# A change to a kernel

A Trainium2 kernel in raw Bass. Each change is traced through the code before it is run; then its result is given, and at the end why.

## The inputs

From the reference program:

~~~python
D_MODEL = 1024
BATCH = 1
SEQ = 128
DEPTH = 2
DEC_BATCH = 1
DEC_SEQ = 256
PAST_LEN = 128
GRID_W = 64
N_EVEN = (DEPTH + 1) // 2
N_ODD = DEPTH // 2
LRU_WIDTH = D_MODEL // 2
LRU_HEADS = 8
LRU_BLOCK = LRU_WIDTH // LRU_HEADS
LRU_C = 8.0
LRU_CONV = 4
SC_WIDTH = D_MODEL // 2
SC_CONV = 3
IN_WIDTH = 2 * LRU_WIDTH + 3 * SC_WIDTH
N_HEADS = 16
HEAD_DIM = D_MODEL // N_HEADS
WIN_R = 8
WIN_C = 16
Q_BLOCK = 128
D_FF = 2816
N_EXPERTS = 8
TOP_K = 2
EPS = 1e-6
NEG_INF = -1e30
kernel_name = "hybrid_diffusion_rglru_shortconv_natten_moe_step"
~~~

The reference program's inputs, by name, type and shape:

~~~text
x_prompt: float32 [1, 128, 1024]
x_sample: float32 [1, 256, 1024]
state_lru: float32 [1, 1, 2, 512]
cache_k: float32 [1, 1, 16, 128, 64]
cache_v: float32 [1, 1, 16, 128, 64]
c: float32 [1, 1024]
c_ctx: float32 [1024]
norm1_g: float32 [2, 1024]
norm2_g: float32 [2, 1024]
w_mod: float32 [2, 1024, 6144]
b_mod: float32 [2, 6144]
w_in: float32 [1, 1024, 2560]
lru_conv_w: float32 [1, 4, 512]
lru_conv_b: float32 [1, 512]
lru_wa: float32 [1, 2, 8, 64, 64]
lru_ba: float32 [1, 2, 512]
lru_wx: float32 [1, 2, 8, 64, 64]
lru_bx: float32 [1, 2, 512]
lru_lam: float32 [1, 2, 512]
sc_conv_w: float32 [1, 3, 512]
sc_conv_b: float32 [1, 512]
w_out: float32 [1, 1024, 1024]
ffn_w_gate: float32 [1, 1024, 2816]
ffn_w_up: float32 [1, 1024, 2816]
ffn_w_down: float32 [1, 2816, 1024]
w_qkv: float32 [1, 1024, 3072]
w_o: float32 [1, 1024, 1024]
rpb: float32 [1, 16, 15, 31]
w_router: float32 [1, 1024, 8]
moe_w_gate: float32 [1, 8, 1024, 2816]
moe_w_up: float32 [1, 8, 1024, 2816]
moe_w_down: float32 [1, 8, 2816, 1024]
final_g: float32 [1024]
~~~

## The kernel

This version passes the check below. Parts that the changes do not touch are left out, as marked.

~~~python
from contextlib import ExitStack
import numpy as np
import concourse.bass as bass
from concourse import mybir
F32 = mybir.dt.float32
F32R = mybir.dt.float32r
I32 = mybir.dt.int32
U32 = mybir.dt.uint32
ALU = mybir.AluOpType
ACT = mybir.ActivationFunctionType
AX_X = mybir.AxisListType.X
P = 128
D = 1024
KC = D // P
T_PROMPT, T_SAMPLE = 128, 256
TILES = (T_PROMPT + T_SAMPLE) // P
GRID_W = 64
HEADS, HD = 16, 64
WIN_C, RPB_R, RPB_C = 16, 15, 31
LRU_W = 512
LC = LRU_W // P
LRU_C = 8.0
D_FF = 2816
SF = 256
WIDTH = [SF] * (D_FF // SF - 1) + [SF // 2] * 2
START = [sum(WIDTH[:j]) for j in range(len(WIDTH))]
STEPS = len(WIDTH)
PIECES = 4
EXPERTS = 8
EPS = 1e-6
NEG = -1e30
GAP = 2
W = T_PROMPT + GAP + T_SAMPLE
S0 = T_PROMPT + GAP
TOK = [0, S0, S0 + P]
SLOT = 6144
SLOTS = 3
UNIT = 2048
SPLIT = 2 * 2 * KC * 2 * SF
COL = {}
def columns():
    at = 0
    for name, n in (("c", 8), ("c_ctx", 8), ("norm1", 16),
                    ("norm2", 16), ("conv_w", 16), ("conv_b", 4), ("ba", 8), ("bx", 8), ("lam", 8),
                    ("sc_w", 12), ("sc_b", 4), ("state", 8)):
        COL[name] = at
        at += n
    return at
N_COLS = columns()
assert N_COLS <= P
MODS = 6 * D
GROUP = 4 * 256
SHIFT_SCALE = 2 * KC
C_ID, C_BEFORE, C_ONES, C_MASK, C_NEG, C_IOTA = 0, 128, 256, 384, 448, 512
C_TOKEN, C_EXP, C_ROW = C_IOTA + 384, C_IOTA + 387, C_IOTA + 395
N_CONST = C_ROW + 8
WORK = 18560
# ... lines 58 to 74 left out
def hybrid_step(nc, consts, x_prompt, x_sample, state_lru, cache_k, cache_v, c, c_ctx, norm1_g, norm2_g,
# ... lines 76 to 80 left out
    with ctx:
        def sb(name, shape, dt=F32):
            return ctx.enter_context(nc.sbuf_tensor(name, shape, dt))
        def sem(name):
            return ctx.enter_context(nc.semaphore(name))
        hn_rows = nc.dram_tensor("hn_rows", (P * TILES, D), F32, kind="Internal").ap()
        mod_rows = nc.dram_tensor("mod_rows", (2, 2 * MODS), F32, kind="Internal").ap()
        y_rows = nc.dram_tensor("y_rows", (EXPERTS * P * TILES + P, D), F32, kind="Internal").ap()
        ring = sb("ring", [P, SLOTS, SLOT])
        mod_extra = sb("mod_extra", [P, UNIT])
        k_sb = sb("k_sb", [P, N_CONST])
        vec_rows = sb("vec_rows", [P, 2, P])
# ... lines 93 to 98 left out
        stats = sb("stats", [P, 8, 4])
# ... lines 100 to 102 left out
        with ExitStack() as first:
            work = first.enter_context(nc.sbuf_tensor("work", [P, WORK], F32))
            xn = first.enter_context(nc.sbuf_tensor("xn", [P, KC * W], F32))
            hn_t = first.enter_context(nc.sbuf_tensor("hn_t", [P, KC, W], F32))
# ... lines 107 to 111 left out
        def at(off, *dims):
            n = int(np.prod(dims))
            v = work[:, off:off + n]
            if len(dims) == 2:
                v = v.rearrange("p (a b) -> p a b", a=dims[0])
            if len(dims) == 3:
                v = v.rearrange("p (a b c) -> p a b c", a=dims[0], b=dims[1])
            return v
        ident = k_sb[:, C_ID:C_ID + P]
        before = k_sb[:, C_BEFORE:C_BEFORE + P]
        ones = k_sb[:, C_ONES:C_ONES + P]
        xn_tok = xn[:, 0:TILES * D].rearrange("p (t d) -> p t d", t=TILES)
        y_t = xn[:, :].rearrange("p (c w) -> p c w", c=KC)
        PW = W + 3
# ... lines 126 to 145 left out
        bias = at(0, HEADS * 6, GRID_W)
        o = HEADS * 6 * GRID_W
        q_t = at(o, KC, W)
        kk_t = at(o + KC * W, KC, W)
        v_tok = at(o + 2 * KC * W, TILES, D)
        o += 2 * KC * W + TILES * D
        kc_t = at(o, KC, P)
        vc = at(o + D, D)
        s_buf = mod_extra[:, 0:768].rearrange("p (a b) -> p a b", a=2)
        p_buf = mod_extra[:, 768:1536].rearrange("p (a b) -> p a b", a=2)
# ... lines 156 to 162 left out
        def step_buffers(off):
            return at(off, SF), at(off + SF, SF), at(off + 2 * SF, 2, P)
# ... lines 165 to 193 left out
        ps = ctx.enter_context(nc.psum_tensor("ps", [P, 8, 512], F32))
        s_const, s_x, s_vec, s_bd, s_cache, s_bias, s_router = (sem("ld_" + n) for n in
            ("const", "x", "vec", "bd", "cache", "bias", "router"))
# ... lines 197 to 204 left out
        mod_used = sem("mod_used")
        vec_t, cols_ok, cond_ok = sem("vec_turned"), sem("cols_ok"), sem("cond_ok")
        mod_ok = sem("mod_ok")
        mod_copied, mod_bias_in, mod_row_ok, mod_stored, mod_in = (sem("mod_" + n) for n in
            ("copied", "bias_in", "row_ok", "stored", "rows_in"))
        gains_ok = sem("gains_ok")
        ssq_ok, std_ok, xn_ok = sem("ssq_ok"), sem("std_ok"), sem("xn_ok")
        var_ok = sem("var_ok")
        nt_done = sem("norm_turned")
        hn_dve, hn_act = sem("hn_dve"), sem("hn_act")
# ... lines 215 to 222 left out
        out_ps, res_ok = sem("mix_product"), sem("residual_ok")
# ... lines 224 to 229 left out
        qk_ps, qk_ok, v_ps, v_ok = sem("qk_ps"), sem("qk_ok"), sem("v_ps"), sem("v_ok")
# ... lines 231 to 246 left out
        qk_dve, ctx_d, ot_d, ffn_ps = sem("qk_dve_ok"), sem("ctx_dve_ok"), sem("o_t_dve"), sem("ffn_ps")
# ... lines 248 to 250 left out
        F_IN, F_OUT, F_FFN = 0, 5, 7
        F_QKV = F_FFN + STEPS
        F_O = F_QKV + 6
        F_MOE = F_O + 2
        n_dma = [1] * F_FFN + [2] * STEPS + [1] * (F_MOE - F_QKV)
        def slot_of(n):
            return n % SLOTS
        def filled(n):
            return 16 * sum(n_dma[m] for m in range(n + 1) if m % SLOTS == n % SLOTS)
        def frees(n):
            return n == F_OUT or n == F_O
        def last_use(n):
            if frees(n):
                return ring_free[slot_of(n)], sum(frees(m) for m in range(n + 1) if m % SLOTS == n % SLOTS)
            if n < F_OUT:
                return pj, first_item["xcvbg"[n]] + 4
            if F_FFN <= n < F_QKV:
                return lo_ok, PIECES * (n - F_FFN + 1)
            if F_QKV <= n < F_QKV + 4:
                return qk_ps, 4 * (n - F_QKV + 1)
            if F_QKV + 4 <= n < F_O:
                return v_ps, 3 * (n - F_QKV - 3)
            return out_ps, TILES * {F_OUT + 1: 1, F_O + 1: 3}[n]
        TURNS = STEPS // SLOTS
        BASE_FULL = [16 * sum(n_dma[m] for m in range(F_MOE) if m % SLOTS == s) for s in range(SLOTS)]
        def mod_slot(s):
            return mod_extra[:, :] if s == 3 else ring[:, s, 2 * UNIT:3 * UNIT]
        def slab(n):
            return ring[:, slot_of(n), 0:4096].rearrange("p (k f) -> p k f", k=KC)
        def gate_up_raw(s, j):
            return ring[:, s, 0:4096].rearrange("p (g x) -> p g x", g=2)[:, :, 0:KC * WIDTH[j]]\
                .rearrange("p g (k f) -> p g k f", k=KC)
        def down_raw(s, j):
            return ring[:, s, 4096:4096 + WIDTH[j] // P * D].rearrange("p (f d) -> p f d", d=D)
        def split_piece(j, s, part, n):
            k = slice(n * KC // PIECES, (n + 1) * KC // PIECES)
            return (gate_up_raw(s, j)[:, :, k, :],
                    split[:, j % 2, part, k, 0:2 * WIDTH[j]].rearrange("p k (g f) -> p g k f", g=2))
        def cols_of(j):
            return slice(START[j], START[j] + WIDTH[j])
        kview = "(k p) f -> p k f"
        IN_ORDER = [0, 3, 4, 2, 1]
        QKV_ORDER = [2, 3, 0, 1, 4, 5]
        MOD_SPLIT = [(0, 2), (2, 4), (4, 6), (6, 8), (8, 10), (10, 12)]
        items = []
        for g, (kind, eng) in enumerate((("x", "d"), ("c", "a"), ("gate", "a"), ("v", "d"), ("b", "a"), ("g", "a"))):
            for m in range(16 if kind == "gate" else 4):
# ... lines 298 to 300 left out
        for kind, m, eng in items:
# ... lines 302 to 304 left out
        for n, (kind, m, eng) in enumerate(items):
            first_item.setdefault(kind, n)
        PB = 6
        units = [(t, h) for t in (1, 2, 0) for h in range(HEADS)]
        def reverse(v):
            return v.rearrange("p (t q) -> p t q", t=2)[:, :, ::-1]
        def by_tile(v):
            return v.rearrange("p (t q) -> p t q", t=2)
        block = ctx.enter_context(nc.Block())
        @block.sync
        def _(sp):
            def fill(n, dst, src):
                if n >= SLOTS:
                    sp.wait_ge(*last_use(n - SLOTS))
                sp.dma_start(dst, src).then_inc(ring_full[slot_of(n)], 16)
            def mod_group(src, g, first):
                for s in range(4):
                    if not first:
                        sp.wait_ge(mod_used, g * 4 + (s - 3))
                    sp.dma_start(mod_slot(s).rearrange("p (k f) -> p k f", k=KC),
                                 src(s)).then_inc(mod_full[s], 16)
            w0, w1 = (w_mod[l].rearrange(kview, p=P) for l in range(2))
            mod_group(lambda s: w0[:, :, s * 256:(s + 1) * 256], 0, True)
            mod_group(lambda s: w0[:, :, (4 + s) * 256:(5 + s) * 256], 1, False)
            win = w_in[0].rearrange(kview, p=P)
            for f in range(5):
                g = IN_ORDER[f]
                fill(F_IN + f, slab(F_IN + f), win[:, :, g * 512:(g + 1) * 512])
                lo, hi = MOD_SPLIT[f + 1]
                wl, off = (w0, 0) if hi <= 6 else (w1, 6)
                with sp.Fori(lo, hi) as g:
                    mod_group(lambda s: wl[:, :, bass.ds(((g - off) * 4 + s) * 256, 256)], g, False)
# ... lines 337 to 370 left out
            def gate_up_fill(e, j):
                s = slot_of(F_MOE + j)
                for g, wt in enumerate((wge, wue)):
                    sp.dma_start(gate_up_raw(s, j)[:, g], wt[:, bass.ds(e, 1), :, cols_of(j)]
                                 .rearrange("p e k f -> p (e k) f")).then_inc(ring_full[s], 16)
            def down_fill(e, j):
                s = slot_of(F_FFN + j)
                sp.dma_start(down_raw(s, j), wde[:, bass.ds(e, 1), START[j] // P:(START[j] + WIDTH[j]) // P]
                             .rearrange("p e f d -> p (e f) d")).then_inc(down_full[s], 16)
# ... lines 380 to 418 left out
            def ordered(ins):
                n_chain[0] += 1
                ins.then_inc(chain_p, 1)
                pool.wait_ge(chain_p, n_chain[0])
# ... lines 423 to 429 left out
            def load_mod_bias(g):
                pool.dma_start(mod_bias, bias_rows[g * GROUP:(g + 1) * GROUP].partition_broadcast(2))\
                    .then_inc(mod_bias_in, 16)
            def load_mod_rows(a, b, count):
                pool.wait_ge(mod_stored, 16 * count)
                for g in range(2):
                    pool.dma_start(vec_rows[0:b - a, g, :],
                                   mod_rows[g, a * P:b * P].rearrange("(r p) -> r p", p=P)).then_inc(mod_in, 16)
# ... lines 438 to 459 left out
            def gather(k, col):
                table = (idx_a, idx_b)[k]
                pool.tensor_copy(idx_now[:, k:k + 1], table[:, col]).then_inc(idx_ok[k], 1)
            def gather_rows(k):
                pool.indirect_dma_start(
                    out=xg[k], out_offset=None, in_=hn_rows,
                    in_offset=bass.IndirectOffsetOnAxis(ap=idx_now[:, k:k + 1], axis=0),
                ).then_inc(gathered[k], 16)
# ... lines 468 to 488 left out
        def _(act):
            n_chain = [0]
            def ordered(ins):
                n_chain[0] += 1
                ins.then_inc(chain_a, 1)
                act.wait_ge(chain_a, n_chain[0])
# ... lines 495 to 523 left out
            act.activation(cond[:, :, 1], cols[:, COL["c"]:COL["c"] + 8], ACT.Silu).then_inc(cond_ok, 1)
            def mod_out(*groups):
                for g in groups:
                    if g:
                        act.wait_ge(mod_stored, 16 * g)
                    for hf in range(2):
                        act.wait_ge(mod_used, 4 * g + 2 * hf + 2)
                        act.activation(mod_row[:, 512 * hf:512 * hf + 512], ps[0:2, 6 + hf, :],
                                       ACT.Copy).then_inc(mod_copied, 1)
            def squares(n):
                if n == 0:
                    act.wait_ge(s_x, 32)
                else:
                    act.wait_ge(res_ok, n * TILES)
                for t in range(TILES):
                    act.activation(xn_tok[:, t, :], x[:, t, :], ACT.Square,
                                   accum_out=stats[:, n, t:t + 1]).then_inc(ssq_ok, 1)
            def norm(n):
                if n:
                    squares(n)
                act.wait_ge(var_ok, n + 1)
                act.activation(stats[:, n, 0:3], stats[:, n, 0:3], ACT.Sqrt).then_inc(std_ok, 1)
                if n == 4:
                    return
                act.wait_ge(gains_ok, n + 1)
                base = (n // 2) * 48 + (n % 2) * 24
                for ci in range(KC):
                    if ci % 2:
                        act.wait_ge(nt_done, n * KC + ci + 1)
                        for g, (lo, hi, plo) in enumerate(((0, T_PROMPT, 0), (S0, W, P))):
                            ins = act.activation(hn_t[:, ci, lo:hi], ps[:, ci, plo:plo + hi - lo], ACT.Identity,
                                                 bias=modv[:, base + ci, g:g + 1], scale=gains[:, ci, g:g + 1])
                        ins.then_inc(hn_act, 1)
            def gate_in(n):
                at_ = (n // 2) * MODS + (3 * (n % 2) + 2) * D
                if n:
                    act.wait_ge(res_ok, n * TILES)
                else:
                    act.wait_ge(mod_stored, 16 * (2 * MODS // GROUP))
                for g in range(2):
                    act.dma_start(gate_b[:, g, :], mod_rows[g, at_:at_ + D].partition_broadcast(P)).then_inc(gb_ok, 16)
            act.sem_inc(mod_copied, 2)
            squares(0)
            mod_out(0, 1)
            norm(0)
            act.wait_ge(lam_e, 1)
            act.activation(lamz, lamz, ACT.Exp).then_inc(lam_e, 1)
            mods_before = {"c": (2, 3), "gate": (4, 5), "g": (8, 9)}
            for n, (kind, m, eng) in enumerate(items):
                if eng != "a":
                    continue
# ... lines 575 to 591 left out
                if kind == "gate" and m == 15:
                    act.wait_ge(lam_ok, 1)
                    for d in range(2):
                        if d:
                            act.wait_ge(mix_ok, 1)
                        act.wait_ge(ev_a, [v for (s, v), it in zip(ev_n, items) if it[:2] == ("gate", 15)][0])
                        for ch in range(LC):
                            act.activation(dec[:, ch, :], gr[d][:, ch, :], ACT.Exp,
# ... lines 600 to 603 left out
                        ins.then_inc(tanh_ok, 1)
                        act.wait_ge(m_ok, d + 1)
                        act.activation(gr[d], gr[d], ACT.Sqrt).then_inc(root_ok, 1)
                        mod_out(6 + d)
            mod_out(10, 11)
            gate_in(0)
            act.wait_ge(zero_ok, 1)
            busy = [y_rows[(e * TILES + 1) * P:(e + 1) * TILES * P, :] for e in range(EXPERTS)]
# ... lines 612 to 616 left out
            def split_high(j, s):
                for n in range(PIECES):
                    raw, high = split_piece(j, s, 0, n)
                    act.activation(high, raw, ACT.Copy).then_inc(hi_ok, 1)
            def split_high_ffn(j):
                n = F_FFN + j
                act.wait_ge(ring_full[slot_of(n)], filled(n))
                split_high(j, slot_of(n))
            act.wait_ge(y_ok, 1)
            act.wait_ge(st_t, 1)
            split_high_ffn(0)
            split_high_ffn(1)
            norm(1)
            act.wait_ge(nt_done, 2 * KC)
            act.wait_ge(hn_dve, 2 * 4)
            act.wait_ge(hn_act, 2 * 4)
            for t in range(TILES):
                act.activation(hn_hi[:, :, TOK[t]:TOK[t] + P], hn_t[:, :, TOK[t]:TOK[t] + P],
                               ACT.Copy).then_inc(hx_hi, 1)
            gate_in(1)
            def silu(k, j, count, buf):
                act.wait_ge(gu_ready[k], count + 1)
                act.activation(buf[0][:, 0:WIDTH[j]], ps[:, 0, 0:WIDTH[j]], ACT.Silu).then_inc(silu_ok[k], 1)
            for j in range(STEPS):
# ... lines 641 to 646 left out
            for n in range(16):
                if n % 2:
                    act.wait_ge(qk_ps, n + 1)
                    m = n % 8
                    if n < 8:
                        act.activation(kk_t[:, m, :], ps[:, n % 6, 0:W], ACT.Copy).then_inc(qk_ok, 1)
                    else:
                        act.activation(q_t[:, m, 0:P], ps[:, n % 6, 0:P], ACT.Copy, scale=HD ** -0.5)
                        act.activation(by_tile(q_t[:, m, S0:W]), reverse(ps[:, n % 6, S0:W]), ACT.Copy,
                                       scale=HD ** -0.5).then_inc(qk_ok, 1)
            for n in range(6):
                if n % 2:
                    act.wait_ge(v_ps, n + 1)
                    f, t = n // 3, n % 3
                    act.activation(v_tok[:, t, f * 512:(f + 1) * 512], ps[:, n, :], ACT.Copy).then_inc(v_ok, 1)
            act.wait_ge(v_ok, 3)
            act.wait_ge(v_dve_ok, 3)
            act.dma_start(new_v[0, 0].rearrange("h s d -> s h d"),
                          v_tok[:, 0, :].rearrange("p (h d) -> p h d", h=HEADS)).then_inc(st_kv, 16)
            act.wait_ge(kt_ok, 1)
            act.dma_start(new_k[0, 0].rearrange("h s d -> s h d"),
# ... lines 668 to 714 left out
            def turned_in(k, count):
                act.wait_ge(xg_turned[k], count)
                for hf in range(2):
                    ins = act.activation(xg_hi[k][:, 4 * hf:4 * hf + 4, :],
                                         ps[:, 6 + hf, :].rearrange("p (a b) -> p a b", a=4), ACT.Copy)
                ins.then_inc(xgt_a[k], 1)
# ... lines 721 to 731 left out
                def split_ahead(j, of_round):
                    s = slot_of(F_MOE + j)
                    act.wait_ge(ring_full[s], of_round * (32 * TURNS) + (BASE_FULL[s] + 32 * (j // SLOTS + 1)))
                    split_high(j, s)
# ... lines 736 to 777 left out
        def _(dve):
            n_chain = [0]
            def ordered(ins):
                n_chain[0] += 1
                ins.then_inc(chain_d, 1)
                dve.wait_ge(chain_d, n_chain[0])
            def col(name, n):
                return cols[:, COL[name] + n:COL[name] + n + 1]
            def mod_columns(a, b, bank):
                dve.wait_ge(vec_t, 2 if a == 0 else 3)
                dve.tensor_copy(modv[:, a:b, :],
                                ps[:, bank, 0:2 * P].rearrange("p (g m) -> p m g", g=2)[:, 0:b - a, :]).then_inc(mod_ok, 1)
            def set_gains(n):
                base = (n // 2) * 48 + (n % 2) * 24 + 8
                name = ("norm1", "norm2")[n % 2]
                g0 = COL[name] + 8 * (n // 2)
                if n:
                    dve.wait_ge(hn_act, 4 * n)
                dve.scalar_tensor_tensor(out=gains[:, :, :], in0=modv[:, base:base + 8, :], scalar=1.0,
                                         in1=cols[:, g0:g0 + 8].unsqueeze(2).to_broadcast([P, 8, 2]),
                                         op0=ALU.add, op1=ALU.mult).then_inc(gains_ok, 1)
            def norm(n):
                if n < 4:
                    set_gains(n)
                dve.wait_ge(ssq_ok, TILES * (n + 1))
                st = stats[:, n, 0:3]
                dve.tensor_scalar(st, st, 1.0 / D, EPS, ALU.mult, ALU.add).then_inc(var_ok, 1)
                dve.wait_ge(std_ok, n + 1)
                ordered(dve.reciprocal(st, st))
                if n == 4:
                    return
                for t in range(TILES):
                    dve.tensor_scalar(xn_tok[:, t, :], x[:, t, :], stats[:, n, t:t + 1], None, ALU.mult).then_inc(xn_ok, 1)
                base = (n // 2) * 48 + (n % 2) * 24
                dve.wait_ge(gains_ok, n + 1)
                for ci in range(0, KC, 2):
                    dve.wait_ge(nt_done, n * KC + ci + 1)
                    for g, (lo, hi, plo) in enumerate(((0, T_PROMPT, 0), (S0, W, P))):
                        ins = dve.tensor_scalar(hn_t[:, ci, lo:hi], ps[:, ci, plo:plo + hi - lo],
                                                gains[:, ci, g:g + 1], modv[:, base + ci, g:g + 1], ALU.mult, ALU.add)
                    ins.then_inc(hn_dve, 1)
            def residual(n, bank):
                dve.wait_ge(gb_ok, 32 * (n + 1))
                for t in range(TILES):
                    dve.wait_ge(out_ps, n * TILES + t + 1)
                    for hf in range(2):
                        lo, hi = hf * 512, hf * 512 + 512
                        b = ps[:, bank(t, hf), :]
                        dve.tensor_tensor(b, b, gate_b[:, min(t, 1), lo:hi], ALU.mult).then_inc(chain_d, 1)
                        n_chain[0] += 1
                    dve.wait_ge(chain_d, n_chain[0])
                    for hf in range(2):
                        lo, hi = hf * 512, hf * 512 + 512
                        ins = dve.tensor_tensor(x[:, t, lo:hi], x[:, t, lo:hi], ps[:, bank(t, hf), :], ALU.add)
                        if hf == 0:
                            n_chain[0] += 1
                            ins.then_inc(chain_d, 1)
                        else:
                            ins.then_inc(res_ok, 1)
            dve.wait_ge(vec_t, 1)
            dve.tensor_copy(cols[:, 0:N_COLS], ps[:, 0, 0:N_COLS]).then_inc(cols_ok, 1)
            dve.wait_ge(cols_ok, 1)
            lam = cols[:, COL["lam"]:COL["lam"] + 2 * LC]
            ordered(dve.scalar_tensor_tensor(out=lamz, in0=lam, scalar=-1.0, in1=lam, op0=ALU.mult, op1=ALU.min))
            dve.tensor_scalar(lamp, lam, -1.0, 0.0, ALU.mult, ALU.max).then_inc(lam_e, 1)
            mod_columns(0, SHIFT_SCALE, 6)
            dve.wait_ge(mod_ok, 1)
            dve.wait_ge(s_x, 32)
            norm(0)
            dve.wait_ge(lam_e, 2)
# ... lines 848 to 920 left out
            dve.tensor_copy(st_rows[0:8, :], ps[0:8, 7, 0:P]).then_inc(st_r, 1)
            def split_low(j, s, count, pieces):
                for n in pieces:
                    raw, high = split_piece(j, s, 0, n)
                    _, low = split_piece(j, s, 1, n)
                    dve.wait_ge(hi_ok, count + (n + 1))
                    dve.tensor_tensor(low, raw, high.bitcast(F32), ALU.subtract).then_inc(lo_ok, 1)
            def split_low_ffn(j, pieces):
                split_low(j, slot_of(F_FFN + j), PIECES * j, pieces)
            for j in range(2):
                split_low_ffn(j, range(PIECES))
            mod_columns(SHIFT_SCALE, 96, 6)
            residual(0, lambda t, hf: 3 * hf + t)
            dve.wait_ge(mod_ok, 2)
            norm(1)
            dve.wait_ge(nt_done, 2 * KC)
            for t in range(TILES):
                tok = slice(TOK[t], TOK[t] + P)
                dve.wait_ge(hx_hi, t + 1)
                dve.tensor_tensor(hn_lo[:, :, tok], hn_t[:, :, tok], hn_hi[:, :, tok].bitcast(F32),
                                  ALU.subtract).then_inc(hx_lo, 1)
            def hidden(k, j, count, buf):
                w = WIDTH[j]
                dve.wait_ge(silu_ok[k], count + 1)
                dve.tensor_tensor(buf[1][:, 0:w], buf[0][:, 0:w], ps[:, 0, w:2 * w], ALU.mult).then_inc(h_ok[k], 1)
            def hidden_turned(k, j, count, buf):
                w = WIDTH[j]
                dve.wait_ge(h_turned[k], count + 1)
                dve.tensor_copy(buf[2][:, 0:w // P, :], ps[:, 1, 0:w].rearrange("p (f t) -> p f t", t=P))\
                    .then_inc(ht_ok[k], 1)
# ... lines 951 to 956 left out
                    hidden_turned(k, j, j, ffn_buf)
                    if ahead:
                        split_low_ffn(j + 2, range(PIECES // 2, PIECES))
            residual(1, lambda t, hf: 2 + 2 * t + hf)
            norm(2)
            for n in range(0, 16, 2):
                dve.wait_ge(qk_ps, n + 1)
                m = n % 8
                if n < 8:
                    dve.tensor_copy(kk_t[:, m, :], ps[:, n % 6, 0:W]).then_inc(qk_dve, 1)
                else:
                    dve.tensor_scalar(q_t[:, m, 0:P], ps[:, n % 6, 0:P], HD ** -0.5, None, ALU.mult)
                    dve.tensor_scalar(by_tile(q_t[:, m, S0:W]), reverse(ps[:, n % 6, S0:W]), HD ** -0.5, None,
                                      ALU.mult).then_inc(qk_dve, 1)
            dve.wait_ge(kt_ps, 1)
            dve.tensor_copy(k_out, ps[:, 6:8, :].rearrange("p a b -> p (a b)")).then_inc(kt_ok, 1)
            for n in range(0, 6, 2):
                dve.wait_ge(v_ps, n + 1)
                f, t = n // 3, n % 3
                dve.tensor_copy(v_tok[:, t, f * 512:(f + 1) * 512], ps[:, n, :]).then_inc(v_dve_ok, 1)
            dve.wait_ge(ctx_t, 1)
            dve.tensor_copy(kc_t[:, 0:4, :], ps[:, 6, :].rearrange("p (a b) -> p a b", a=4)).then_inc(ctx_d, 1)
            dve.wait_ge(bias_ok, 1)
            for u, (t, h) in enumerate(units):
# ... lines 981 to 1077 left out
            def turned_in(k, count):
                dve.wait_ge(xgt_a[k], count)
                for hf in range(2):
                    c_ = slice(4 * hf, 4 * hf + 4)
                    ins = dve.tensor_tensor(xg_lo[k][:, c_, :], ps[:, 6 + hf, :].rearrange("p (a b) -> p a b", a=4),
                                            xg_hi[k][:, c_, :].bitcast(F32), ALU.subtract)
                ins.then_inc(xgt_d[k], 1)
# ... lines 1085 to 1090 left out
                def split_ahead(j, of_round, pieces):
                    split_low(j, slot_of(F_MOE + j), of_round * (PIECES * STEPS) + PIECES * (STEPS + j), pieces)
# ... lines 1093 to 1124 left out
            for t in range(TILES):
# ... lines 1126 to 1129 left out
                ordered(dve.tensor_tensor(a, a, gate_b[:, min(t, 1), :], ALU.mult))
                dve.tensor_tensor(x[:, t, :], x[:, t, :], a, ALU.add).then_inc(res_ok, 1)
            dve.wait_ge(res_ok, 4 * TILES)
            norm(4)
            dve.wait_ge(s_fin, 16)
# ... lines 1135 to 1138 left out
        def _(pe):
            def turn(dst, src):
                return pe.transpose(dst, src, ident[0:src.shape[0], 0:src.shape[0]])
            def norm(n):
                pe.wait_ge(xn_ok, TILES * (n + 1))
                for ci in range(KC):
                    for t in range(TILES):
                        ins = turn(ps[:, ci, t * P:(t + 1) * P], xn_tok[:, t, ci * P:(ci + 1) * P])
                    ins.then_inc(nt_done, 1)
            def hn_ready(n):
                pe.wait_ge(hn_dve, 4 * (n + 1))
                pe.wait_ge(hn_act, 4 * (n + 1))
            def mod_groups(lo, hi):
                with pe.Fori(lo, hi) as g:
                    for s in range(4):
                        if s % 2 == 0:
                            pe.wait_ge(mod_copied, g * 2 + (s // 2 + 1))
                        pe.wait_ge(mod_full[s], g * 16 + 16)
                        wt = mod_slot(s).rearrange("p (k f) -> p k f", k=KC)
                        for k in range(KC):
                            ins = pe.matmul(ps[0:2, 6 + s // 2, (s % 2) * 256:(s % 2 + 1) * 256], cond[:, k, :],
                                            wt[:, k, :], start=(k == 0), stop=(k == KC - 1))
                        ins.then_inc(mod_used, 1)
            def turn_mod_rows(n_rows, count):
                pe.wait_ge(mod_in, count)
                for g in range(2):
                    ins = turn(ps[:, 6, g * P:g * P + n_rows], vec_rows[0:n_rows, g, :])
                ins.then_inc(vec_t, 1)
            def full(n):
                pe.wait_ge(ring_full[slot_of(n)], filled(n))
            pe.wait_ge(s_const, 16)
            pe.wait_ge(s_vec, 16 * 12)
            turn(ps[:, 0, 0:N_COLS], vec_rows[0:N_COLS, 0, :]).then_inc(vec_t, 1)
            pe.wait_ge(cond_ok, 2)
            mod_groups(0, 2)
            turn_mod_rows(SHIFT_SCALE, 32)
            pe.wait_ge(mod_ok, 1)
            norm(0)
            hn_ready(0)
            pe.wait_ge(gap_ok, 3)
            fill_n = {"x": 0, "c": 1, "v": 2, "b": 3, "g": 4}
            after = {"x": (2, 4), "c": (4, 6), "v": (6, 8), "b": (8, 10), "g": (10, 12)}
            for n, (kind, m, eng) in enumerate(items):
                if n >= PB:
                    pe.wait_ge(*ev_n[n - PB])
                if kind == "gate":
                    if n == first_item["gate"]:
                        pe.wait_ge(s_bd, 16 * 8)
                    pe.wait_ge(xc_ok, m % 4 + 1)
                    pe.matmul(ps[:, n % PB, 0:W], bd[:, m, :], xc[:, m % 4, :], start=True, stop=True).then_inc(pj, 1)
                    continue
                f = fill_n[kind]
# ... lines 1191 to 1194 left out
                                    start=(k == 0), stop=(k == KC - 1))
                ins.then_inc(pj, 1)
                if m == 3:
                    mod_groups(*after[kind])
            def product(n_sub, base_fill, lhs, bank):
                for f in range(2):
                    n = base_fill + f
                    full(n)
                    for t in range(TILES):
                        for k in range(KC):
                            ins = pe.matmul(ps[:, bank(t, f), :], lhs[:, k, TOK[t]:TOK[t] + P], slab(n)[:, k, :],
                                            start=(k == 0), stop=(k == KC - 1))
                        if f == 1:
                            ins.then_inc(out_ps, 1)
                    if f == 0:
                        ins.then_inc(ring_free[slot_of(n)], 1)
                        if n == F_OUT:
                            turn_mod_rows(96 - SHIFT_SCALE, 64)
            pe.wait_ge(ev_a, ev_n[-1][1])
            pe.wait_ge(st_ok, 2)
            pe.wait_ge(mod_copied, 2 + 2 * (2 * MODS // GROUP))
            turn(ps[0:8, 7, 0:P], st8).then_inc(st_t, 1)
            pe.wait_ge(y_ok, 1)
            product(0, F_OUT, y_t, lambda t, f: 3 * f + t)
            def gate_up(j, hi, lo, k):
                w = WIDTH[j]
                for c_ in range(KC):
                    for n, (xt, part) in enumerate(((hi, 0), (hi, 1), (lo, 0))):
                        ins = pe.matmul(ps[:, 0, 0:2 * w], xt(c_), split[:, j % 2, part, c_, 0:2 * w],
                                        start=(c_ == 0 and n == 0), stop=(c_ == KC - 1 and n == 2))
                ins.then_inc(gu_ready[k], 1)
            def turn_hidden(k, j, count, buf):
                pe.wait_ge(h_ok[k], count + 1)
                for f in range(WIDTH[j] // P):
                    ins = turn(ps[:, 1, f * P:(f + 1) * P], buf[1][:, f * P:(f + 1) * P])
                ins.then_inc(h_turned[k], 1)
            def down(s, j, k, count, buf):
                pe.wait_ge(ht_ok[k], count + 1)
                last = WIDTH[j] // P - 1
                for f in range(last + 1):
                    for hf in range(2):
                        ins = pe.matmul(ps[:, 2 + 2 * k + hf, :], buf[2][:, f, :],
                                        down_raw(s, j)[:, f, hf * 512:(hf + 1) * 512],
                                        start=(j == 0 and f == 0), stop=(j == STEPS - 1 and f == last))
                return ins
# ... lines 1240 to 1299 left out
            for u in range(n_units + 2):
                if u < n_units:
# ... lines 1302 to 1304 left out
                        pe.wait_ge(s_ok, 2 * (u - 1))
                    q = q_t[r:r + 64, ci, TOK[t]:TOK[t] + P]
                    if t:
                        pe.matmul(ps[:, u % 2, 0:256], q, kk_t[r:r + 64, ci, S0:W], start=True, stop=True)
                        ins = pe.matmul(ps[:, u % 2, 256:384], q, kc_t[r:r + 64, ci, :], start=True, stop=True)
                    else:
                        ins = pe.matmul(ps[:, u % 2, 0:P], q, kk_t[r:r + 64, ci, 0:P], start=True, stop=True)
                    ins.then_inc(sc_ps, 1)
# ... lines 1313 to 1376 left out
            def turn_gathered(k, count):
                pe.wait_ge(gathered[k], count)
                for c_ in range(KC):
                    ins = turn(ps[:, 6 + c_ // 4, (c_ % 4) * P:(c_ % 4 + 1) * P], xg[k][:, c_ * P:(c_ + 1) * P])
                ins.then_inc(xg_turned[k], 1)
# ... lines 1382 to 1424 left out
_INS = ['x_prompt', 'x_sample', 'state_lru', 'cache_k', 'cache_v', 'c', 'c_ctx', 'norm1_g', 'norm2_g', 'w_mod', 'b_mod',
# ... lines 1426 to 1428 left out
_OUTS = [(1, 128, 1024), (1, 256, 1024), (1, 1, 2, 512), (1, 1, 16, 128, 64), (1, 1, 16, 128, 64)]
def kernel(**inputs):
# ... lines 1431 to 1434 left out
    args = [nc.dram_tensor("shape_constants_dram", (P, N_CONST), F32, kind="ExternalInput").ap()]
    for name in _INS:
        a = np.ascontiguousarray(inputs[name])
        arrays[f"in_{name}_dram"] = a
        args.append(nc.dram_tensor(f"in_{name}_dram", a.shape, mybir.dt.from_np(a.dtype), kind="ExternalInput").ap())
    for i, shape in enumerate(_OUTS):
        args.append(nc.dram_tensor(f"out_{i}_dram", shape, F32, kind="ExternalOutput").ap())
# ... lines 1442 to 1445 left out
~~~

## The check

Each version is built for the chip and then run in the instruction-level simulator with its race detector on. The run must end, and the outputs must be finite and agree with the reference within bounds. A version can fail by a data race, a semaphore race, a deadlock, NaN or inf, wrong values, a read of memory that it has not written, or a refusal by the build. The simulator fills memory that was never written with NaN and refuses most reads of bytes that still belong to an earlier tile.

## Change 1, to the kernel above

~~~diff
--- before.py
+++ after.py
@@ -146,10 +146,10 @@
         bias = at(0, HEADS * 6, GRID_W)
         o = HEADS * 6 * GRID_W
         q_t = at(o, KC, W)
-        kk_t = at(o + KC * W, KC, W)
-        v_tok = at(o + 2 * KC * W, TILES, D)
+        kk_t = at(o + KC * W, KC, W + P)
+        kc_t = kk_t[:, :, W:W + P]
+        v_tok = at(o + 2 * KC * W + D, TILES, D)
         o += 2 * KC * W + TILES * D
-        kc_t = at(o, KC, P)
         vc = at(o + D, D)
         s_buf = mod_extra[:, 0:768].rearrange("p (a b) -> p a b", a=2)
         p_buf = mod_extra[:, 768:1536].rearrange("p (a b) -> p a b", a=2)
@@ -208,7 +208,8 @@
         mod_copied, mod_bias_in, mod_row_ok, mod_stored, mod_in = (sem("mod_" + n) for n in
             ("copied", "bias_in", "row_ok", "stored", "rows_in"))
         gains_ok = sem("gains_ok")
-        ssq_ok, std_ok, xn_ok = sem("ssq_ok"), sem("std_ok"), sem("xn_ok")
+        ssq_ok, std_ok, rms_ok = sem("ssq_ok"), sem("std_ok"), sem("rms_ok")
+        xn_ok, xn_act = sem("xn_ok"), sem("xn_act_ok")
         var_ok = sem("var_ok")
         nt_done = sem("norm_turned")
         hn_dve, hn_act = sem("hn_dve"), sem("hn_act")
@@ -291,7 +292,7 @@
         kview = "(k p) f -> p k f"
         IN_ORDER = [0, 3, 4, 2, 1]
         QKV_ORDER = [2, 3, 0, 1, 4, 5]
-        MOD_SPLIT = [(0, 2), (2, 4), (4, 6), (6, 8), (8, 10), (10, 12)]
+        MOD_SPLIT = {"x": (4, 6), "c": (6, 8), "v": (8, 10), "b": (10, 12), "g": ()}
         items = []
         for g, (kind, eng) in enumerate((("x", "d"), ("c", "a"), ("gate", "a"), ("v", "d"), ("b", "a"), ("g", "a"))):
             for m in range(16 if kind == "gate" else 4):
@@ -325,12 +326,15 @@
                                  src(s)).then_inc(mod_full[s], 16)
             w0, w1 = (w_mod[l].rearrange(kview, p=P) for l in range(2))
             mod_group(lambda s: w0[:, :, s * 256:(s + 1) * 256], 0, True)
-            mod_group(lambda s: w0[:, :, (4 + s) * 256:(5 + s) * 256], 1, False)
+            with sp.Fori(1, 4) as g:
+                mod_group(lambda s: w0[:, :, bass.ds((g * 4 + s) * 256, 256)], g, False)
             win = w_in[0].rearrange(kview, p=P)
             for f in range(5):
                 g = IN_ORDER[f]
                 fill(F_IN + f, slab(F_IN + f), win[:, :, g * 512:(g + 1) * 512])
-                lo, hi = MOD_SPLIT[f + 1]
+                if not MOD_SPLIT["xcvbg"[f]]:
+                    continue
+                lo, hi = MOD_SPLIT["xcvbg"[f]]
                 wl, off = (w0, 0) if hi <= 6 else (w1, 6)
                 with sp.Fori(lo, hi) as g:
                     mod_group(lambda s: wl[:, :, bass.ds(((g - off) * 4 + s) * 256, 256)], g, False)
@@ -531,11 +535,11 @@
                         act.activation(mod_row[:, 512 * hf:512 * hf + 512], ps[0:2, 6 + hf, :],
                                        ACT.Copy).then_inc(mod_copied, 1)
             def squares(n):
-                if n == 0:
-                    act.wait_ge(s_x, 32)
-                else:
-                    act.wait_ge(res_ok, n * TILES)
                 for t in range(TILES):
+                    if n == 0:
+                        act.wait_ge(s_x, 32)
+                    else:
+                        act.wait_ge(res_ok, (n - 1) * TILES + t + 1)
                     act.activation(xn_tok[:, t, :], x[:, t, :], ACT.Square,
                                    accum_out=stats[:, n, t:t + 1]).then_inc(ssq_ok, 1)
             def norm(n):
@@ -545,6 +549,10 @@
                 act.activation(stats[:, n, 0:3], stats[:, n, 0:3], ACT.Sqrt).then_inc(std_ok, 1)
                 if n == 4:
                     return
+                act.wait_ge(rms_ok, n + 1)
+                act.activation(xn_tok[:, 1, :], x[:, 1, :], ACT.Copy, scale=stats[:, n, 1:2]).then_inc(xn_act, 1)
+                if n == 0:
+                    mod_out(3)
                 act.wait_ge(gains_ok, n + 1)
                 base = (n // 2) * 48 + (n % 2) * 24
                 for ci in range(KC):
@@ -564,11 +572,11 @@
                     act.dma_start(gate_b[:, g, :], mod_rows[g, at_:at_ + D].partition_broadcast(P)).then_inc(gb_ok, 16)
             act.sem_inc(mod_copied, 2)
             squares(0)
-            mod_out(0, 1)
+            mod_out(0, 1, 2)
             norm(0)
             act.wait_ge(lam_e, 1)
             act.activation(lamz, lamz, ACT.Exp).then_inc(lam_e, 1)
-            mods_before = {"c": (2, 3), "gate": (4, 5), "g": (8, 9)}
+            mods_before = {"c": (4, 5), "gate": (6, 7), "g": (10, 11)}
             for n, (kind, m, eng) in enumerate(items):
                 if eng != "a":
                     continue
@@ -604,8 +612,7 @@
                         ins.then_inc(tanh_ok, 1)
                         act.wait_ge(m_ok, d + 1)
                         act.activation(gr[d], gr[d], ACT.Sqrt).then_inc(root_ok, 1)
-                        mod_out(6 + d)
-            mod_out(10, 11)
+                        mod_out(8 + d)
             gate_in(0)
             act.wait_ge(zero_ok, 1)
             busy = [y_rows[(e * TILES + 1) * P:(e + 1) * TILES * P, :] for e in range(EXPERTS)]
@@ -625,7 +632,6 @@
             act.wait_ge(y_ok, 1)
             act.wait_ge(st_t, 1)
             split_high_ffn(0)
-            split_high_ffn(1)
             norm(1)
             act.wait_ge(nt_done, 2 * KC)
             act.wait_ge(hn_dve, 2 * 4)
@@ -633,6 +639,7 @@
             for t in range(TILES):
                 act.activation(hn_hi[:, :, TOK[t]:TOK[t] + P], hn_t[:, :, TOK[t]:TOK[t] + P],
                                ACT.Copy).then_inc(hx_hi, 1)
+            split_high_ffn(1)
             gate_in(1)
             def silu(k, j, count, buf):
                 act.wait_ge(gu_ready[k], count + 1)
@@ -649,7 +656,7 @@
                     act.wait_ge(qk_ps, n + 1)
                     m = n % 8
                     if n < 8:
-                        act.activation(kk_t[:, m, :], ps[:, n % 6, 0:W], ACT.Copy).then_inc(qk_ok, 1)
+                        act.activation(kk_t[:, m, 0:W], ps[:, n % 6, 0:W], ACT.Copy).then_inc(qk_ok, 1)
                     else:
                         act.activation(q_t[:, m, 0:P], ps[:, n % 6, 0:P], ACT.Copy, scale=HD ** -0.5)
                         act.activation(by_tile(q_t[:, m, S0:W]), reverse(ps[:, n % 6, S0:W]), ACT.Copy,
@@ -803,10 +810,11 @@
                 st = stats[:, n, 0:3]
                 dve.tensor_scalar(st, st, 1.0 / D, EPS, ALU.mult, ALU.add).then_inc(var_ok, 1)
                 dve.wait_ge(std_ok, n + 1)
-                ordered(dve.reciprocal(st, st))
+                dve.reciprocal(st, st).then_inc(rms_ok, 1)
+                dve.wait_ge(rms_ok, n + 1)
                 if n == 4:
                     return
-                for t in range(TILES):
+                for t in (0, 2):
                     dve.tensor_scalar(xn_tok[:, t, :], x[:, t, :], stats[:, n, t:t + 1], None, ALU.mult).then_inc(xn_ok, 1)
                 base = (n // 2) * 48 + (n % 2) * 24
                 dve.wait_ge(gains_ok, n + 1)
@@ -816,9 +824,9 @@
                         ins = dve.tensor_scalar(hn_t[:, ci, lo:hi], ps[:, ci, plo:plo + hi - lo],
                                                 gains[:, ci, g:g + 1], modv[:, base + ci, g:g + 1], ALU.mult, ALU.add)
                     ins.then_inc(hn_dve, 1)
-            def residual(n, bank):
+            def residual(n, bank, tiles=range(TILES)):
                 dve.wait_ge(gb_ok, 32 * (n + 1))
-                for t in range(TILES):
+                for t in tiles:
                     dve.wait_ge(out_ps, n * TILES + t + 1)
                     for hf in range(2):
                         lo, hi = hf * 512, hf * 512 + 512
@@ -840,7 +848,7 @@
             lam = cols[:, COL["lam"]:COL["lam"] + 2 * LC]
             ordered(dve.scalar_tensor_tensor(out=lamz, in0=lam, scalar=-1.0, in1=lam, op0=ALU.mult, op1=ALU.min))
             dve.tensor_scalar(lamp, lam, -1.0, 0.0, ALU.mult, ALU.max).then_inc(lam_e, 1)
-            mod_columns(0, SHIFT_SCALE, 6)
+            mod_columns(0, SHIFT_SCALE, 0)
             dve.wait_ge(mod_ok, 1)
             dve.wait_ge(s_x, 32)
             norm(0)
@@ -927,8 +935,7 @@
                     dve.tensor_tensor(low, raw, high.bitcast(F32), ALU.subtract).then_inc(lo_ok, 1)
             def split_low_ffn(j, pieces):
                 split_low(j, slot_of(F_FFN + j), PIECES * j, pieces)
-            for j in range(2):
-                split_low_ffn(j, range(PIECES))
+            split_low_ffn(0, range(PIECES))
             mod_columns(SHIFT_SCALE, 96, 6)
             residual(0, lambda t, hf: 3 * hf + t)
             dve.wait_ge(mod_ok, 2)
@@ -939,6 +946,7 @@
                 dve.wait_ge(hx_hi, t + 1)
                 dve.tensor_tensor(hn_lo[:, :, tok], hn_t[:, :, tok], hn_hi[:, :, tok].bitcast(F32),
                                   ALU.subtract).then_inc(hx_lo, 1)
+            split_low_ffn(1, range(PIECES))
             def hidden(k, j, count, buf):
                 w = WIDTH[j]
                 dve.wait_ge(silu_ok[k], count + 1)
@@ -957,13 +965,15 @@
                     hidden_turned(k, j, j, ffn_buf)
                     if ahead:
                         split_low_ffn(j + 2, range(PIECES // 2, PIECES))
-            residual(1, lambda t, hf: 2 + 2 * t + hf)
+                    if j == STEPS - 1 and k:
+                        residual(1, lambda t, hf: 2 + 2 * t + hf, (k - 1,))
+            residual(1, lambda t, hf: 2 + 2 * t + hf, (TILES - 1,))
             norm(2)
             for n in range(0, 16, 2):
                 dve.wait_ge(qk_ps, n + 1)
                 m = n % 8
                 if n < 8:
-                    dve.tensor_copy(kk_t[:, m, :], ps[:, n % 6, 0:W]).then_inc(qk_dve, 1)
+                    dve.tensor_copy(kk_t[:, m, 0:W], ps[:, n % 6, 0:W]).then_inc(qk_dve, 1)
                 else:
                     dve.tensor_scalar(q_t[:, m, 0:P], ps[:, n % 6, 0:P], HD ** -0.5, None, ALU.mult)
                     dve.tensor_scalar(by_tile(q_t[:, m, S0:W]), reverse(ps[:, n % 6, S0:W]), HD ** -0.5, None,
@@ -1140,11 +1150,15 @@
             def turn(dst, src):
                 return pe.transpose(dst, src, ident[0:src.shape[0], 0:src.shape[0]])
             def norm(n):
-                pe.wait_ge(xn_ok, TILES * (n + 1))
-                for ci in range(KC):
-                    for t in range(TILES):
+                for t in range(TILES):
+                    if t == 1:
+                        pe.wait_ge(xn_act, n + 1)
+                    else:
+                        pe.wait_ge(xn_ok, 2 * n + 1 + t // 2)
+                    for ci in range(KC):
                         ins = turn(ps[:, ci, t * P:(t + 1) * P], xn_tok[:, t, ci * P:(ci + 1) * P])
-                    ins.then_inc(nt_done, 1)
+                        if t == TILES - 1:
+                            ins.then_inc(nt_done, 1)
             def hn_ready(n):
                 pe.wait_ge(hn_dve, 4 * (n + 1))
                 pe.wait_ge(hn_act, 4 * (n + 1))
@@ -1159,10 +1173,10 @@
                             ins = pe.matmul(ps[0:2, 6 + s // 2, (s % 2) * 256:(s % 2 + 1) * 256], cond[:, k, :],
                                             wt[:, k, :], start=(k == 0), stop=(k == KC - 1))
                         ins.then_inc(mod_used, 1)
-            def turn_mod_rows(n_rows, count):
+            def turn_mod_rows(n_rows, count, bank):
                 pe.wait_ge(mod_in, count)
                 for g in range(2):
-                    ins = turn(ps[:, 6, g * P:g * P + n_rows], vec_rows[0:n_rows, g, :])
+                    ins = turn(ps[:, bank, g * P:g * P + n_rows], vec_rows[0:n_rows, g, :])
                 ins.then_inc(vec_t, 1)
             def full(n):
                 pe.wait_ge(ring_full[slot_of(n)], filled(n))
@@ -1170,14 +1184,14 @@
             pe.wait_ge(s_vec, 16 * 12)
             turn(ps[:, 0, 0:N_COLS], vec_rows[0:N_COLS, 0, :]).then_inc(vec_t, 1)
             pe.wait_ge(cond_ok, 2)
-            mod_groups(0, 2)
-            turn_mod_rows(SHIFT_SCALE, 32)
+            mod_groups(0, 3)
+            turn_mod_rows(SHIFT_SCALE, 32, 0)
+            mod_groups(3, 4)
             pe.wait_ge(mod_ok, 1)
             norm(0)
             hn_ready(0)
             pe.wait_ge(gap_ok, 3)
             fill_n = {"x": 0, "c": 1, "v": 2, "b": 3, "g": 4}
-            after = {"x": (2, 4), "c": (4, 6), "v": (6, 8), "b": (8, 10), "g": (10, 12)}
             for n, (kind, m, eng) in enumerate(items):
                 if n >= PB:
                     pe.wait_ge(*ev_n[n - PB])
@@ -1195,7 +1209,8 @@
                                     start=(k == 0), stop=(k == KC - 1))
                 ins.then_inc(pj, 1)
                 if m == 3:
-                    mod_groups(*after[kind])
+                    if MOD_SPLIT[kind]:
+                        mod_groups(*MOD_SPLIT[kind])
             def product(n_sub, base_fill, lhs, bank):
                 for f in range(2):
                     n = base_fill + f
@@ -1209,7 +1224,7 @@
                     if f == 0:
                         ins.then_inc(ring_free[slot_of(n)], 1)
                         if n == F_OUT:
-                            turn_mod_rows(96 - SHIFT_SCALE, 64)
+                            turn_mod_rows(96 - SHIFT_SCALE, 64, 6)
             pe.wait_ge(ev_a, ev_n[-1][1])
             pe.wait_ge(st_ok, 2)
             pe.wait_ge(mod_copied, 2 + 2 * (2 * MODS // GROUP))
@@ -1305,8 +1320,7 @@
                         pe.wait_ge(s_ok, 2 * (u - 1))
                     q = q_t[r:r + 64, ci, TOK[t]:TOK[t] + P]
                     if t:
-                        pe.matmul(ps[:, u % 2, 0:256], q, kk_t[r:r + 64, ci, S0:W], start=True, stop=True)
-                        ins = pe.matmul(ps[:, u % 2, 256:384], q, kc_t[r:r + 64, ci, :], start=True, stop=True)
+                        ins = pe.matmul(ps[:, u % 2, 0:384], q, kk_t[r:r + 64, ci, S0:W + P], start=True, stop=True)
                     else:
                         ins = pe.matmul(ps[:, u % 2, 0:P], q, kk_t[r:r + 64, ci, 0:P], start=True, stop=True)
                     ins.then_inc(sc_ps, 1)
~~~

### Trace

1. Hunks in order.
- Layout: `kk_t` becomes KC x (W + P), `kc_t` is its tail, `v_tok` moves.
- Semaphores: `rms_ok` and `xn_act` are new.
- `MOD_SPLIT` becomes a dict; SP loads mod groups 1 to 3 before the first slab.
- ACT: `squares` waits per tile; `norm` scales tile 1 itself and calls `mod_out(3)` at n == 0; the `mod_out` schedule shifts by two groups; `split_high_ffn(1)` moves; the kk copy is bounded by 0:W.
- DVE: the reciprocal increments `rms_ok`; tiles 0 and 2 only; `residual` takes tiles; `mod_columns` reads bank 0; `split_low_ffn(1)` moves; `residual(1)` is spread over the last FFN step.
- PE: `norm` is tile-outer; `turn_mod_rows` takes a bank; mod groups run 0-2, turn, 3; one 384-column score matmul.

2. Layout. W = 386, so `kk_t` is 8*514 = 4112 columns, from o+3088 to o+7200. `v_tok` starts at o + 2*3088 + 1024 = o+7200 and ends at o+10272. `vc` is at o+9248+1024 = o+10272. There is no overlap, and the end, 6144+11296 = 17440, is inside WORK = 18560.

3. Score matmul. `kk_t[r:r + 64, ci, S0:W + P]` is columns 130 to 514, which is 384: 256 sample keys, then 128 context keys. That is the order of the two old products. The output is 384 fp32 in one bank, within the 512 limit. The context half is written under the name `kc_t`, for instance by `dve.tensor_copy(kc_t[:, 0:4, :], ...)`. The PE waits before the units are left out; the old second product read the same data.

4. Mod loads. SP waits `mod_used >= g*4 + (s-3)`. For g=1, s=0 this is 1; for g=3, s=3 it is 12; for g=11, s=0 it is 41. Each says that the previous group in that slot is consumed. The source for g=3, s=3 is columns 3840 to 4096 of w0. Then x takes (4,6) from w0, c (6,8) from w1 with off 6, v (8,10), b (10,12). PE uses the same dict after m == 3, so the orders agree.

5. Can the mod chain lock? PE group 2 needs `mod_copied` 5 and 6: two from `sem_inc` plus four from `mod_out(0, 1)`. Group 3 needs 7 and 8, which `mod_out(2)` supplies. ACT's `mod_out(2)` needs `mod_stored` 32 and `mod_used` 10 and 12, and PE reaches 12 in `mod_groups(0, 3)`. The later ones shift uniformly: (4,5) before c, (6,7) before gate, 8+d at gate 15, (10,11) before g. No cycle shows. The Pool stream that stores the rows is left out.

6. Bank 0 for the turned rows. The earlier contents of bank 0 were copied by DVE before `cols_ok`; PE passes `cond_ok` 2, which follows the ACT work on `cols`. After the turn, PE waits `mod_ok` 1 before `norm(0)` writes bank 0. That closes bank 0.

7. Banks 6 and 7 in `norm(0)`: is group 3 copied out before the transposes land there? Group 3 is written by `pe.matmul(ps[0:2, 6 + s // 2, ...])`, so it lies in partitions 0:2 of banks 6 and 7. Its reader is `mod_out(3)`: `act.activation(mod_row[...], ps[0:2, 6 + hf, :], ...)`.
On ACT the order is: sqrt with `std_ok`; wait `rms_ok` 1; the tile 1 copy with `xn_act`; then `mod_out(3)`, which first waits `mod_stored` 48.
On PE the order is: `mod_groups(3, 4)`; wait `mod_ok` 1; `norm(0)`. At t=0 it waits `xn_ok` 1 and transposes into `ps[:, ci, 0:P]` for ci = 0..7, banks 6 and 7 included. `xn_ok` comes from DVE after `rms_ok`, with no dependence on `mod_copied` 9 or 10. At t=1 it waits `xn_act` 1, which is incremented before `mod_out(3)` begins. At t=2 it waits `xn_ok` 2, again from DVE.
`mod_ok` 1 comes from the shift and scale columns of groups 0 and 1 and says nothing of group 3. The first PE wait that covers `mod_out(3)` is `hn_ready(0)`, after all the transposes.
So the PE write of banks 6 and 7 and the ACT read of the same bytes in partitions 0:2 are unordered. In the old code `mod_out(0, 1)` preceded `std_ok`, and `std_ok` led to `xn_ok`, which gave the order. The PSUM page says that a TensorE write against a ScalarE read in one bank and quadrant is a collision even without shared bytes. Here the bytes are shared too, and group 3 can be lost before it is copied.

8. The scaled copy on ACT. Its scale is a [P,1] fp32 SBUF operand; the ScalarE page lists per-partition pointers for scale. `stats` is final at `rms_ok`. The earlier write of `xn_tok[:, 1, :]` by `squares` is complete, since `ssq_ok` led to `var_ok`, which ACT waits on. This closes.

9. `squares(1)` per tile: what does it overwrite? `xn_tok` and `y_t` are both views of `xn`. `squares(1)` at t=0 waits only `res_ok` 1 and writes columns 0 to 1023, which are chunks 0, 1 and most of 2 of `y_t` (386 columns each, all tokens). `res_ok` 1 follows `out_ps` 1, which `product(0, F_OUT, y_t, ...)` increments after t=0 of f=1. PE then still reads `y_t` for t=1 and t=2, chunks 0 to 2 included. The old wait was for `res_ok` 3, hence `out_ps` 3, the end of the reads. The new wait leaves ACT's write unordered with those reads: a second race.

10. The rest, briefly. `res_ok` counts 3(n-1)+t+1 match tile order. `residual(1)` for tile k-1 waits `out_ps` 4 then 5; the PE order in that loop is left out, so nothing is claimed. The `split_high_ffn(1)` and `split_low_ffn(1)` calls move together and keep their counts, hi before lo.

11. Weighing. The step 7 fault is met first, in the first norm: no semaphore path joins the ACT reads of banks 6 and 7 to the PE transposes, on any schedule. Step 9 adds a second unordered pair in SBUF. Wrong values could follow from either, but the race detector should report the unordered access first. The forecast is a data race.

Verdict before the run: it fails with a data race (chance of passing: 3 in 100).

### Result

The version failed with a data race.

~~~text
PsumBankConflict: PSUM bank conflict (core 0): PE WRITE(ps) and the earlier Activation READ(ps) both use PSUM bank 6, partitions 0-31, and nothing orders them: the earlier instruction is Activation instruction #38 and engine PE is only synchronized with Activation instructions through #36.
Prior Instruction I-955 : ACT Activation wait:S[mod_used]>=14 out=[dt.float32@work_set+16384:[[18560, 2], [1, 512]]] in=[dt.float32@ps_set+3072:[[4096, 2], [1, 512]], 0, 1, 0] func=ActivationFunctionType.Copy  update:S[mod_copied]++1
Current Instruction I-4137 :  PE Matmult out=[dt.float32@ps_set+3072:[[4096, 128], [1, 128]]] in=[dt.float32@k_sb_set:[[915, 128], [1, 128]], dt.float32@xn_set+768:[[3088, 128], [1, 128]]] start_tensor_calc=True stop_tensor_calc=True is_transpose=True tile_size=(128, 128) tile_position=(0, 0) 
~~~

## Trying a fix

Step 7 found this. The later PE WRITE of bank 6 is a `norm(0)` transpose; the earlier Activation READ, #38 with `wait:S[mod_used]>=14`, is the first half of `mod_out(3)`, and PE is ordered only through #36. PE must wait for both group 3 copies, `mod_copied` 10. Step 9's second fault needs its own wait.

~~~diff
--- before.py
+++ after.py
@@ -536,4 +536,6 @@
                                        ACT.Copy).then_inc(mod_copied, 1)
             def squares(n):
+                if n % 2:
+                    act.wait_ge(out_ps, n * TILES)
                 for t in range(TILES):
                     if n == 0:
@@ -1189,4 +1191,5 @@
             mod_groups(3, 4)
             pe.wait_ge(mod_ok, 1)
+            pe.wait_ge(mod_copied, 2 + 2 * 4)
             norm(0)
             hn_ready(0)
~~~

`mod_copied` 10 is two from `sem_inc` plus eight from four groups, and ACT reaches it without any `norm(0)` transpose. For odd n, `out_ps` at n * TILES ends the PE reads of the product before `squares` writes `xn`, while `res_ok` stays per tile. Risks are hidden: the spread `residual(1)` against the left-out PE order, and `squares(4)` if `xn` likely shares bytes with late buffers. A pass is somewhat more likely than not. Chance of passing: 69 in 100.

The patched version passed the check.

The run confirms that both waits together pass the check; it was not run on a chip. The `mod_copied` wait cures the reported fault, though it also holds the transposes for banks 0 to 5; waiting at ci 6 of tile 0 would let that tile's transposes into banks 0 to 5 go first. The `out_ps` wait, not proven alone, follows from the code at n == 1 and gives up squaring during the product. At n == 3 it rests on left-out lines, as does the remark on `squares(4)`.

## Why change 1 failed

The rule is in the message and on the Trainium skill's PSUM page: accesses by different engines must be ordered per bank and quadrant. Before the change, only groups 0 and 1 were written before `norm(0)`, and both copy-outs came ahead of `std_ok` on ACT, so the chain to `xn_ok` covered them. The change brings group 3's matmuls ahead of the `norm(0)` transposes, but places its copy-out after `std_ok` and `xn_act`.

The page says the chip does not arbitrate, and that colliding readers mostly get wrong data. Transposes that land first would replace group 3 in columns 0 to 383 of each bank. A chip could raise the collision error or copy wrong group 3 values; the timing there was not run.

The trace in hindsight. The forecast of a data race was right, and step 7 decided it. These points hold on a recheck: `vc` at o+10272 and the end at 17440; SP waits of 1, 12 and 41; group 3 copies raising `mod_copied` to 9 and 10.

The second fault, in step 9, is sound from the code, though the first run stopped before it. The patched version orders `squares(1)` after the product's reads of `y_t` by a wait for `out_ps` 3, so no run shows that fault by itself.

Steps 3, 5, 6 and 10 touched left-out lines: the wait before the score units, the Pool stores, the start of the `cond` work, and the PE order in the FFN loop. The pass of the patched version bears them out for the schedule that was run.

To carry over. When a PSUM copy-out is placed on its engine after the semaphore increment that orders earlier copy-outs before the next writer of that bank, trace that writer's waits back and check that one covers the new copy.
